# A change to a kernel

A Trainium2 kernel in raw Bass for eight cores. Each change is traced through the code before it is run; then its result is given, and at the end why.

## The inputs

From the reference program:

~~~python
D_MODEL = 1024
BATCH = 1
SEQ = 1024
DEPTH = 1
HEAD_DIM = 64
N_Q_HEADS = 8
N_KV_HEADS = 2
GROUP = N_Q_HEADS // N_KV_HEADS
WINDOW = 128
BLOCK = 128
ATTN_WIDTH = N_Q_HEADS * HEAD_DIM
KV_WIDTH = N_KV_HEADS * HEAD_DIM
CONV_WIDTH_CH = 512
CONV_TAPS = 3
MIX_WIDTH = ATTN_WIDTH + CONV_WIDTH_CH
IN_WIDTH = ATTN_WIDTH + 2 * KV_WIDTH + 3 * CONV_WIDTH_CH
D_FF = 2816
EPS = 1e-6
NEG_INF = -1e30
kernel_name = "hybrid_swa_sink_shortconv_convffn"
_drawn_inputs = setup_inputs
def setup_inputs(seed: int = 0) -> dict:
    key = jax.random.key(seed)
    ks = jax.random.split(key, 16)
    f = jnp.float32
    L = DEPTH
    def gain(k, n):
        return jnp.ones((L, n), f) + 0.05 * jax.random.normal(k, (L, n), f)
    return {
        "x": jax.random.normal(ks[0], (BATCH, SEQ, D_MODEL), f),
        "attn_norm_w": gain(ks[1], D_MODEL),
        "w_in": jax.random.normal(ks[2], (L, D_MODEL, IN_WIDTH), f) * D_MODEL ** -0.5,
        "q_norm_w": gain(ks[3], HEAD_DIM),
        "k_norm_w": gain(ks[4], HEAD_DIM),
        "sinks": 0.5 * jax.random.normal(ks[5], (L, N_Q_HEADS), f),
        "conv_mix_w": jax.random.normal(ks[6], (L, CONV_TAPS, CONV_WIDTH_CH), f) * CONV_TAPS ** -0.5,
        "attn_out_norm_w": gain(ks[7], ATTN_WIDTH),
        "conv_out_norm_w": gain(ks[8], CONV_WIDTH_CH),
        "w_out": jax.random.normal(ks[9], (L, MIX_WIDTH, D_MODEL), f) * MIX_WIDTH ** -0.5,
        "ffn_norm_w": gain(ks[10], D_MODEL),
        "w_up": jax.random.normal(ks[11], (L, D_MODEL, 2 * D_FF), f) * D_MODEL ** -0.5,
        "ffn_conv_w": jax.random.normal(ks[12], (L, CONV_TAPS, 2 * D_FF), f) * CONV_TAPS ** -0.5,
        "w_down": jax.random.normal(ks[13], (L, D_FF, D_MODEL), f) * D_FF ** -0.5,
    }
def setup_inputs(seed=0):
    import zlib
    import numpy as np
    out = dict(_drawn_inputs(seed))
    spreads = {}
    factors = {'sinks': 8.0}
    for name, (base, spread) in spreads.items():
        noise = np.random.default_rng([zlib.crc32(name.encode()), seed]).standard_normal(out[name].shape)
        drawn = base * np.exp(spread * noise) if base else spread * noise
        out[name] = __import__('jax').numpy.asarray(drawn.astype(out[name].dtype))
    for name, factor in factors.items():
        out[name] = (out[name] * factor).astype(out[name].dtype)
    return out
~~~

## The kernel

This version passes the check below.

~~~python
import numpy as np
import concourse.bass as bass
from concourse import mybir
from contextlib import ExitStack
P = 128
CORES = 8
F32 = mybir.dt.float32
F32R = mybir.dt.float32r
ALU = mybir.AluOpType
ACT = mybir.ActivationFunctionType
D = 1024
SEQ = 1024
OWN = SEQ // CORES
HD = 64
NQ = 8
NKV = 2
GROUP = NQ // NKV
WINDOW = 128
CONV = 512
FF = 2816
TAPS = 3
EPS = 1e-6
NEG = -1e30
KT = D // P
NC = CONV // P
NF = FF // P
LOOK = TAPS - 1
FW = OWN + LOOK
CW = OWN + 2 * LOOK
BACK = LOOK + WINDOW - 1
KW = OWN + BACK
F0 = KW - FW
C0 = KW - CW
G_X = 0
G_F = G_X + KT
G_Q = G_F + KT
G_K = G_Q + 1
G_A = G_K + 1
G_C = G_A + GROUP
T_MIX = G_C + NC
T_FF = T_MIX + NC * TAPS
SINK = T_FF + 2 * NF * TAPS
SINK_H = SINK + NQ
NCOEF = SINK_H + NKV
IDENT = 0
MASK = IDENT + P
MASK_H = MASK + 2 * P
NCONST = MASK_H + BACK
TILE_K, TILE_V, TILE_Q, TILE_C = 0, 1, 2, 2 + GROUP
N_IN = TILE_C + 3 * NC
N_OUT = KT
TILE_OUT = N_IN
TILE_UP = TILE_OUT + N_OUT
CHUNK = 2 * KT * P
SLOTS = 8
OUT_PARTS = [slice(0, 512), slice(512, 768), slice(768, D)]
LAG = 2
RING = LAG + 2
def chunk_order():
    order = [("tiles", t) for t in range(0, TILE_UP, 2)]
    for i in range(NF // 2):
        order += [("tiles", TILE_UP + 4 * i), ("tiles", TILE_UP + 4 * i + 2), ("down", 2 * i)]
    return order
ORDER = chunk_order()
CHUNK_OF = {key: n for n, key in enumerate(ORDER)}
def build(nc):
    x_in_d = nc.dram_tensor("x_cols", (P, KT, KW), F32, kind="ExternalInput").ap()
    coef_d = nc.dram_tensor("coef", (P, NCOEF), F32, kind="ExternalInput").ap()
    const_d = nc.dram_tensor("const", (P, NCONST), F32, kind="ExternalInput").ap()
    w_d = nc.dram_tensor("weights", (len(ORDER), P, CHUNK), F32, kind="ExternalInput").ap()
    out_d = nc.dram_tensor("out_rows", (OWN, D), F32, kind="ExternalOutput").ap()
    with ExitStack() as ctx:
        def sem(name):
            return ctx.enter_context(nc.semaphore(name))
        def sbuf(name, shape, dt=F32):
            return ctx.enter_context(nc.sbuf_tensor(name, shape, dt))
        ring = [sbuf(f"ring{i}", [P, CHUNK]) for i in range(SLOTS)]
        coef = sbuf("coef_sb", [P, NCOEF])
        const = sbuf("const_sb", [P, NCONST])
        ones = sbuf("ones", [P, P])
        head_ones = sbuf("head_ones", [P, P])
        eps = sbuf("eps", [P, 1])
        q_gain = sbuf("q_gain", [P, 1])
        xT = sbuf("xT", [P, KT, KW])
        xg = sbuf("xg", [P, KT, KW])
        xsq = sbuf("xsq", [P, KT, KW])
        x_sum = sbuf("x_sum", [P, KW])
        ln_x = sbuf("ln_x", [P, KW])
        r_x = sbuf("r_x", [P, KW])
        r_xx = sbuf("r_xx", [P, KW])
        k_raw = sbuf("k_raw", [P, KW])
        k_sq = sbuf("k_sq", [P, KW])
        vT = sbuf("vT", [P, KW])
        v_tok = sbuf("v_tok", [P, 3, P])
        q_raw = sbuf("q_raw", [P, GROUP, FW])
        q_sq = sbuf("q_sq", [P, GROUP, FW])
        ln_k = sbuf("ln_k", [P, KW])
        r_k = sbuf("r_k", [P, KW])
        ln_q = sbuf("ln_q", [P, GROUP, FW])
        r_q = sbuf("r_q", [P, GROUP, FW])
        kn = sbuf("kn", [P, KW])
        qn = sbuf("qn", [P, GROUP, FW])
        qn_h = sbuf("qn_h", [P, LOOK * GROUP])
        prob = sbuf("prob", [P, NQ, 2 * P])
        probT = sbuf("probT", [P, 4, GROUP * P])
        mx = sbuf("mx", [P, NQ])
        top = sbuf("top", [P, NQ])
        negm = sbuf("negm", [P, NQ])
        sd = sbuf("sd", [P, NQ])
        es = sbuf("es", [P, NQ])
        den = sbuf("den", [P, NQ])
        dsum = sbuf("dsum", [P, NQ])
        rden = sbuf("rden", [P, NQ])
        HR = LOOK * GROUP
        prob_h = sbuf("prob_h", [HR, NKV, BACK])
        probT_h = sbuf("probT_h", [P, 2 * NKV, HR])
        mx_h = sbuf("mx_h", [HR, NKV])
        top_h = sbuf("top_h", [HR, NKV])
        negm_h = sbuf("negm_h", [HR, NKV])
        sd_h = sbuf("sd_h", [HR, NKV])
        es_h = sbuf("es_h", [HR, NKV])
        den_h = sbuf("den_h", [HR, NKV])
        dsum_h = sbuf("dsum_h", [HR, NKV])
        rden_h = sbuf("rden_h", [HR, NKV])
        aT = sbuf("aT", [P, GROUP, FW])
        a_sq = sbuf("a_sq", [P, GROUP, FW])
        a_pair = sbuf("a_pair", [P, 2, FW])
        ln_a = sbuf("ln_a", [P, FW])
        r_a = sbuf("r_a", [P, FW])
        c_sb = sbuf("c_sb", [P, 2, CW])
        cu = sbuf("cu", [P, 2, CW])
        cacc = sbuf("cacc", [P, 2, FW])
        y = sbuf("y", [P, NC, FW])
        y_sq = sbuf("y_sq", [P, NC, FW])
        y_sum = sbuf("y_sum", [P, FW])
        ln_c = sbuf("ln_c", [P, FW])
        r_c = sbuf("r_c", [P, FW])
        mix = sbuf("mix", [P, KT, FW])
        x1 = sbuf("x1", [P, KT, FW])
        x1g = sbuf("x1g", [P, KT, FW])
        x1_sq = sbuf("x1_sq", [P, KT, FW])
        x1_sum = sbuf("x1_sum", [P, FW])
        ln_f = sbuf("ln_f", [P, FW])
        r_f = sbuf("r_f", [P, FW])
        z = sbuf("z", [P, 2, FW])
        acc_g = sbuf("acc_g", [P, 2, OWN])
        acc_u = sbuf("acc_u", [P, 2, OWN])
        silu_g = sbuf("silu_g", [P, 2, OWN])
        gated = sbuf("gated", [P, 2, OWN])
        act_hi = sbuf("act_hi", [P, RING, OWN], F32R)
        act_lo = sbuf("act_lo", [P, RING, OWN], F32R)
        wd_hi = sbuf("wd_hi", [P, RING, D], F32R)
        wd_lo = sbuf("wd_lo", [P, RING, D], F32R)
        out_sb = prob[:, :, :].rearrange("p h s -> p (h s)")[:, 0:D]
        ident = const[:, IDENT:IDENT + P]
        bank = [ctx.enter_context(nc.psum_tensor(f"bank{i}", [P, 512], F32)) for i in range(8)]
        PROJ = bank[0:3]
        SC = bank[3:7]
        MISC = bank[7]
        PV = [SC[0], SC[2]]
        OUT_BANK = [3, 4, 7, 0, 1, 2, 3, 4]
        UP = bank[0:5]
        SUM_F = bank[5]
        DOWN = bank[6:8]
        TURNED_UP = 4
        TURNED = [UP[(2 * NF - 1 - TURNED_UP) % len(UP)], SUM_F]
        slot_in = [sem(f"slot_in{i}") for i in range(SLOTS)]
        k_tile_in = [sem(f"k_tile_in{i}") for i in range(2)]
        x_in = [sem(f"x_in{i}") for i in range(KT // 2)]
        coef_in = sem("coef_in")
        const_in = sem("const_in")
        out_stored = sem("out_stored")
        set_up = sem("set_up")
        ones_set = sem("ones_set")
        q_gain_set = sem("q_gain_set")
        x_gained = sem("x_gained")
        x_squared = sem("x_squared")
        x_added = sem("x_added")
        x_summed = sem("x_summed")
        x_ln = sem("x_ln")
        x_rms = sem("x_rms")
        rxx_out = sem("rxx_out")
        tile_done = sem("tile_done")
        proj_read = sem("proj_read")
        v_turned = sem("v_turned")
        v_out = sem("v_out")
        k_squared = sem("k_squared")
        q_squared = sem("q_squared")
        qk_summed = sem("qk_summed")
        qk_ln = sem("qk_ln")
        qk_rms = sem("qk_rms")
        qk_normed = sem("qk_normed")
        scores_done = sem("scores_done")
        masked = sem("masked")
        shift = sem("shift")
        exps = sem("exps")
        denom = sem("denom")
        divided = sem("divided")
        prob_turned = sem("prob_turned")
        probT_out = sem("probT_out")
        pv_done = [sem(f"pv_done{n}") for n in range(3)]
        attn_out = sem("attn_out")
        attn_squared = sem("attn_squared")
        attn_added = sem("attn_added")
        attn_summed = sem("attn_summed")
        attn_ln = sem("attn_ln")
        attn_rms = sem("attn_rms")
        mix_attn_out = sem("mix_attn_out")
        conv_chain = sem("conv_chain")
        y_squared = sem("y_squared")
        y_added = sem("y_added")
        y_summed = sem("y_summed")
        y_ln = sem("y_ln")
        y_rms = sem("y_rms")
        mix_conv_out = sem("mix_conv_out")
        x1_out = sem("x1_out")
        x1_gained = sem("x1_gained")
        x1_squared = sem("x1_squared")
        x1_added = sem("x1_added")
        x1_summed = sem("x1_summed")
        x1_ln = sem("x1_ln")
        x1_rms = sem("x1_rms")
        z_out = sem("z_out")
        ff_chain = sem("ff_chain")
        silu_out = sem("silu_out")
        gated_out = sem("gated_out")
        act_hi_out = sem("act_hi_out")
        act_lo_out = sem("act_lo_out")
        wd_hi_out = sem("wd_hi_out")
        wd_lo_out = sem("wd_lo_out")
        down_done = sem("down_done")
        out_done = sem("out_done")
        x1_turned = sem("x1_turned")
        residual_out = sem("residual_out")
        out_copied = [sem(f"out_copied{n}") for n in range(len(OUT_PARTS))]
        def col(c):
            return coef[:, c:c + 1]
        def loaded(key):
            n = CHUNK_OF[key]
            return ring[n % SLOTS], slot_in[n % SLOTS], 16 * (n // SLOTS + 1)
        def conv_tile(j, part):
            return TILE_C + 3 * j + part
        block = ctx.enter_context(nc.Block())
        @block.sync
        def _(sp):
            quarter = CHUNK // 4
            for i in range(2):
                for j in range(2):
                    k = 4 * i + 2 * j
                    sp.dma_start(xT[:, k:k + 2, :], x_in_d[:, k:k + 2, :]).then_inc(x_in[2 * i + j], 16)
                part = slice(i * quarter, (i + 1) * quarter)
                sp.dma_start(ring[0][:, part], w_d[0][:, part]).then_inc(k_tile_in[i], 16)
            sp.dma_start(ring[0][:, 2 * quarter:CHUNK], w_d[0][:, 2 * quarter:CHUNK]).then_inc(slot_in[0], 16)
            for n in range(1, len(ORDER)):
                if n == 2:
                    sp.dma_start(const[:, :], const_d).then_inc(const_in, 16)
                if n >= SLOTS:
                    kind, first = ORDER[n - SLOTS]
                    if kind == "tiles":
                        sp.wait_ge(tile_done, first + 2)
                    else:
                        sp.wait_ge(wd_hi_out, first + 2)
                        sp.wait_ge(wd_lo_out, first + 2)
                sp.dma_start(ring[n % SLOTS][:, :], w_d[n]).then_inc(slot_in[n % SLOTS], 16)
            for n in (1, 2):
                sp.wait_ge(out_copied[n], 1)
                sp.dma_start(out_d[:, OUT_PARTS[n]], out_sb[:, OUT_PARTS[n]]).then_inc(out_stored, 16)
            sp.wait_ge(out_stored, 16 * len(OUT_PARTS))
        @block.gpsimd
        def _(pool):
            pool.memset(eps[:, :], EPS)
            pool.memset(head_ones[:, :], 0.0).then_inc(set_up, 1)
            pool.wait_ge(set_up, 1)
            for h in range(2):
                pool.memset(head_ones[HD * h:HD * (h + 1), HD * h:HD * (h + 1)], 1.0).then_inc(set_up, 1)
            def add_attn_squares(g):
                pool.wait_ge(attn_squared, g + 1)
                pool.tensor_tensor(a_pair[:, g, :], a_sq[:, 2 * g, :], a_sq[:, 2 * g + 1, :], ALU.add).then_inc(attn_added, 1)
            for j in range(1, NC):
                if j == NC - 2:
                    for g in range(2):
                        add_attn_squares(g)
                pool.wait_ge(y_squared, j + 1)
                if j >= 2:
                    pool.wait_ge(y_added, j - 1)
                before = y_sq[:, 0, :] if j == 1 else y_sum[:, :]
                pool.tensor_tensor(y_sum[:, :], before, y_sq[:, j, :], ALU.add).then_inc(y_added, 1)
            for m in range(KT):
                pool.wait_ge(x1_out, m + 1)
                pool.tensor_tensor(x1_sq[:, m, :], x1[:, m, :], x1[:, m, :], ALU.mult).then_inc(x1_squared, 1)
                if m == 0:
                    continue
                pool.wait_ge(x1_squared, m + 1)
                if m >= 2:
                    pool.wait_ge(x1_added, m - 1)
                before = x1_sq[:, 0, :] if m == 1 else x1_sum[:, :]
                pool.tensor_tensor(x1_sum[:, :], before, x1_sq[:, m, :], ALU.add).then_inc(x1_added, 1)
        @block.scalar
        def _(act):
            act.dma_start(coef[:, :], coef_d).then_inc(coef_in, 16)
            nc.scalar.preload_act_table_set("natural_log_exp_and_others")
            def rsqrt_ln(dst, total, width, done):
                act.activation(dst, total, ACT.Ln, bias=eps[:, 0:1], scale=1.0 / width).then_inc(done, 1)
            def rsqrt_exp(dst, ln, done):
                act.activation(dst, ln, ACT.Exp, scale=-0.5).then_inc(done, 1)
            for i in range(KT // 2):
                act.wait_ge(x_in[i], 16)
                act.activation(xsq[:, 2 * i:2 * i + 2, :], xT[:, 2 * i:2 * i + 2, :], ACT.Square).then_inc(x_squared, 1)
            act.wait_ge(set_up, 3)
            act.wait_ge(x_summed, 1)
            rsqrt_ln(ln_x[:, :], MISC[:, 0:KW], D, x_ln)
            act.wait_ge(x_ln, 1)
            rsqrt_exp(r_x[:, :], ln_x[:, :], x_rms)
            act.wait_ge(proj_read, TILE_K + 1)
            act.activation(k_sq[:, :], k_raw[:, :], ACT.Square).then_inc(k_squared, 1)
            act.wait_ge(v_turned, 1)
            act.activation(v_tok[:, :, :], MISC[:, 0:3 * P].rearrange("p (s e) -> p s e", e=P),
                           ACT.Copy).then_inc(v_out, 1)
            for j in range(GROUP):
                act.wait_ge(proj_read, TILE_Q + j + 1)
                act.activation(q_sq[:, j, :], q_raw[:, j, :], ACT.Square).then_inc(q_squared, 1)
            act.wait_ge(qk_summed, 1)
            rsqrt_ln(ln_k[:, :], SC[0][:, 0:KW], HD, qk_ln)
            for j in range(GROUP):
                act.wait_ge(qk_summed, j + 2)
                src = SC[j + 1] if j < 3 else MISC
                rsqrt_ln(ln_q[:, j, :], src[:, 0:FW], HD, qk_ln)
            act.wait_ge(qk_ln, 1)
            rsqrt_exp(r_k[:, :], ln_k[:, :], qk_rms)
            act.wait_ge(qk_ln, 1 + GROUP)
            rsqrt_exp(r_q[:, :, :], ln_q[:, :, :], qk_rms)
            def probT_copy(f):
                act.wait_ge(prob_turned, f + 1)
                act.activation(probT[:, f, :], SC[f][:, :], ACT.Copy).then_inc(probT_out, 1)
            for g in range(NKV):
                act.wait_ge(shift, 3 * g + 3)
                for h in range(GROUP * g, GROUP * (g + 1)):
                    act.activation(prob[:, h, :], prob[:, h, :], ACT.Exp, bias=negm[:, h:h + 1],
                                   accum_out=den[:, h:h + 1])
                cols = slice(GROUP * g, GROUP * (g + 1))
                act.activation(es[:, cols], sd[:, cols], ACT.Exp).then_inc(exps, 1)
            act.wait_ge(shift, 9)
            for g in range(NKV):
                act.activation(prob_h[:, g, :], prob_h[:, g, :], ACT.Exp, bias=negm_h[:, g:g + 1],
                               accum_out=den_h[:, g:g + 1])
            act.activation(es_h[:, :], sd_h[:, :], ACT.Exp).then_inc(exps, 1)
            for j in range(2):
                act.wait_ge(conv_chain, 5 * j + 5)
                act.activation(y_sq[:, j, :], y[:, j, :], ACT.Square).then_inc(y_squared, 1)
            for f in range(4):
                probT_copy(f)
            act.wait_ge(prob_turned, 5)
            act.activation(probT_h[:, :, :], MISC[:, 264:264 + 4 * HR].rearrange("p (s r) -> p s r", r=HR),
                           ACT.Copy).then_inc(probT_out, 1)
            def attn_copy(g):
                act.wait_ge(pv_done[g], 1)
                act.activation(aT[:, 2 * g:2 * g + 2, LOOK:FW], PV[g][:, 0:2 * P].rearrange("p (j t) -> p j t", t=OWN),
                               ACT.Copy).then_inc(attn_out, 1)
            def attn_square(g):
                act.wait_ge(attn_out, g + 2)
                act.activation(a_sq[:, 2 * g:2 * g + 2, :], aT[:, 2 * g:2 * g + 2, :], ACT.Square).then_inc(attn_squared, 1)
            attn_copy(0)
            act.wait_ge(pv_done[2], 1)
            act.activation(aT[:, :, 0:LOOK], MISC[:, 0:HR].rearrange("p (q j) -> p j q", j=GROUP),
                           ACT.Copy).then_inc(attn_out, 1)
            attn_square(0)
            attn_copy(1)
            attn_square(1)
            act.wait_ge(conv_chain, 5 * 2 + 5)
            act.activation(y_sq[:, 2, :], y[:, 2, :], ACT.Square).then_inc(y_squared, 1)
            act.wait_ge(attn_summed, 1)
            rsqrt_ln(ln_a[:, :], SC[1][:, 0:FW], NQ * HD, attn_ln)
            act.wait_ge(attn_ln, 1)
            rsqrt_exp(r_a[:, :], ln_a[:, :], attn_rms)
            act.wait_ge(conv_chain, 5 * NC)
            act.activation(y_sq[:, NC - 1, :], y[:, NC - 1, :], ACT.Square).then_inc(y_squared, 1)
            act.wait_ge(y_summed, 1)
            rsqrt_ln(ln_c[:, :], SC[3][:, 0:FW], CONV, y_ln)
            act.wait_ge(y_ln, 1)
            rsqrt_exp(r_c[:, :], ln_c[:, :], y_rms)
            for m in range(KT):
                act.wait_ge(x1_out, m + 1)
                act.activation(x1g[:, m, :], x1[:, m, :], ACT.Copy, scale=col(G_F + m)).then_inc(x1_gained, 1)
            act.wait_ge(x1_summed, 1)
            rsqrt_ln(ln_f[:, :], SUM_F[:, 0:FW], D, x1_ln)
            act.wait_ge(x1_ln, 1)
            rsqrt_exp(r_f[:, :], ln_f[:, :], x1_rms)
            def round_down(f):
                src, came, value = loaded(("down", f - f % 2))
                act.wait_ge(came, value)
                if f >= RING:
                    act.wait_ge(down_done, f - RING + 1)
                act.activation(wd_hi[:, f % RING, :], src[:, (f % 2) * D:(f % 2 + 1) * D],
                               ACT.Copy).then_inc(wd_hi_out, 1)
            round_down(0)
            for f in range(NF):
                if f < NF - 1:
                    round_down(f + 1)
                act.wait_ge(ff_chain, 6 * f + 3)
                if f >= 2:
                    act.wait_ge(gated_out, f - 1)
                act.activation(silu_g[:, f % 2, :], acc_g[:, f % 2, :], ACT.Silu).then_inc(silu_out, 1)
                act.wait_ge(gated_out, f + 1)
                act.activation(act_hi[:, f % RING, :], gated[:, f % 2, :], ACT.Copy).then_inc(act_hi_out, 1)
            for n in range(2):
                act.wait_ge(x1_turned, n + 1)
                act.activation(out_sb[:, n * 512:(n + 1) * 512], TURNED[n][:, :], ACT.Copy).then_inc(residual_out, 1)
            act.wait_ge(out_copied[0], 1)
            act.dma_start(out_d[:, OUT_PARTS[0]], out_sb[:, OUT_PARTS[0]]).then_inc(out_stored, 16)
        @block.tensor
        def _(pe):
            def product(out, key, t, rhs, first=0, last=KT, before=None):
                w, came, value = loaded(key)
                in_parts = key == ("tiles", 0) and t == 0
                if not in_parts:
                    pe.wait_ge(came, value)
                for k in range(first, last):
                    if in_parts and k % (KT // 2) == 0:
                        pe.wait_ge(k_tile_in[k // (KT // 2)], 16)
                    if before:
                        before(k)
                    mm = pe.matmul(out, w[:, (t * KT + k) * P:(t * KT + k + 1) * P], rhs(k),
                                   start=k == 0, stop=k == KT - 1)
                return mm
            def project(n, between=None):
                start = F0 if TILE_Q <= n < TILE_C or (n >= TILE_C and (n - TILE_C) % 3 == 2) else \
                    C0 if n >= TILE_C else 0
                if n >= 3:
                    pe.wait_ge(proj_read, n - 2)
                def before(k):
                    if n == 0:
                        pe.wait_ge(x_gained, k + 1)
                    if between:
                        between(k)
                product(PROJ[n % 3][:, 0:KW - start], ("tiles", n - n % 2), n % 2,
                        lambda k: xg[:, k, start:KW], before=before).then_inc(tile_done, 1)
            def turn(g):
                pe.wait_ge(divided, g + 1)
                for s in range(2):
                    for i in range(4):
                        mm = pe.transpose(SC[2 * g + s][:, i * P:(i + 1) * P],
                                          prob[:, 4 * g + i, s * P:(s + 1) * P], ident)
                    mm.then_inc(prob_turned, 1)
            def attend(g):
                pe.wait_ge(probT_out, 2 * g + 2)
                for s in range(2):
                    for kv in range(NKV):
                        rows = slice(HD * kv, HD * (kv + 1))
                        mm = pe.matmul(PV[g][rows, 0:2 * P], v_tok[:, 1 + s, rows],
                                       probT[:, 2 * g + s, 2 * kv * P:2 * (kv + 1) * P], start=s == 0, stop=s == 1)
                mm.then_inc(pv_done[g], 1)
            pe.wait_ge(ones_set, 1)
            for _ in range(24):
                pe.matmul(PROJ[2][:, 0:P], ones[:, :], ones[:, :], start=True, stop=True)
            project(TILE_K)
            def sum_squares(k):
                if k == 1:
                    pe.wait_ge(x_added, KT // 2)
                    pe.matmul(MISC[:, 0:KW], ones[:, :], x_sum[:, :], start=True, stop=True).then_inc(x_summed, 1)
            project(TILE_V, sum_squares)
            project(TILE_Q)
            pe.wait_ge(const_in, 16)
            pe.wait_ge(proj_read, TILE_V + 1)
            for s, first in enumerate((0, 1, 1 + P)):
                mm = pe.transpose(MISC[:, s * P:(s + 1) * P], vT[:, first:first + P], ident)
            mm.then_inc(v_turned, 1)
            for j in range(1, GROUP):
                project(TILE_Q + j)
            project(conv_tile(0, 0))
            pe.wait_ge(set_up, 3)
            pe.wait_ge(k_squared, 1)
            pe.matmul(SC[0][:, 0:KW], head_ones[:, :], k_sq[:, :], start=True, stop=True).then_inc(qk_summed, 1)
            for j in range(GROUP):
                pe.wait_ge(q_squared, j + 1)
                if j == 3:
                    pe.wait_ge(v_out, 1)
                pe.matmul((SC[j + 1] if j < 3 else MISC)[:, 0:FW], head_ones[:, :], q_sq[:, j, :],
                          start=True, stop=True).then_inc(qk_summed, 1)
            project(conv_tile(0, 1))
            project(conv_tile(0, 2))
            pe.wait_ge(qk_normed, 2)
            for g in range(2):
                for i in range(2):
                    for kv in range(NKV):
                        rows = slice(HD * kv, HD * (kv + 1))
                        mm = pe.matmul(SC[2 * g + kv][:, i * 2 * P:(i + 1) * 2 * P], qn[rows, 2 * g + i, LOOK:FW],
                                       kn[rows, 1:KW], start=True, stop=True)
                mm.then_inc(scores_done, 1)
            pe.wait_ge(qk_normed, 3)
            def score_back(kv):
                rows = slice(HD * kv, HD * (kv + 1))
                pe.matmul(MISC[0:HR, kv * BACK:(kv + 1) * BACK], qn_h[rows, :], kn[rows, 0:BACK],
                          start=True, stop=True).then_inc(scores_done, 1)
            def score_other_back(k):
                if k == 2:
                    pe.wait_ge(scores_done, 3)
                    score_back(1)
            score_back(0)
            project(conv_tile(1, 0), score_other_back)
            for part in (1, 2):
                project(conv_tile(1, part))
            project(conv_tile(2, 0))
            turn(0)
            project(conv_tile(2, 1))
            turn(1)
            attend(0)
            pe.wait_ge(divided, 3)
            for kv in range(NKV):
                for q in range(LOOK):
                    at = 264 + (kv * LOOK + q) * HR
                    mm = pe.transpose(MISC[:, at:at + HR], prob_h[:, kv, q:q + P], ident[0:HR, 0:HR])
            mm.then_inc(prob_turned, 1)
            project(conv_tile(2, 2))
            pe.wait_ge(probT_out, 5)
            for kv in range(NKV):
                rows = slice(HD * kv, HD * (kv + 1))
                for q in range(LOOK):
                    mm = pe.matmul(MISC[rows, GROUP * q:GROUP * (q + 1)], v_tok[:, q, rows],
                                   probT_h[:, kv * LOOK + q, GROUP * q:GROUP * (q + 1)], start=True, stop=True)
            mm.then_inc(pv_done[2], 1)
            attend(1)
            project(conv_tile(3, 0))
            for g in range(2):
                pe.wait_ge(attn_added, g + 1)
                mm = pe.matmul(SC[1][:, 0:FW], ones[:, :], a_pair[:, g, :], start=g == 0, stop=g == 1)
            mm.then_inc(attn_summed, 1)
            project(conv_tile(3, 1))
            project(conv_tile(3, 2))
            def mixer(m, first, last):
                return product(bank[OUT_BANK[m]][:, 0:FW], ("tiles", TILE_OUT + m - m % 2), m % 2,
                               lambda k: mix[:, k, :], first, last)
            AHEAD = 6
            for m in range(AHEAD):
                if m == 0:
                    pe.wait_ge(mix_attn_out, GROUP)
                if m == 3:
                    pe.wait_ge(y_added, NC - 1)
                    pe.matmul(SC[3][:, 0:FW], ones[:, :], y_sum[:, :], start=True, stop=True).then_inc(y_summed, 1)
                    pe.wait_ge(proj_read, N_IN)
                mixer(m, 0, GROUP)
            pe.wait_ge(mix_conv_out, NC)
            for m in range(AHEAD):
                mixer(m, GROUP, KT).then_inc(tile_done, 1)
            for m in range(AHEAD, KT):
                pe.wait_ge(x1_out, m - AHEAD + 1)
                mixer(m, 0, KT).then_inc(tile_done, 1)
            def up(n):
                if n >= len(UP):
                    pe.wait_ge(z_out, n - len(UP) + 1)
                def gained(k):
                    if n == 0:
                        pe.wait_ge(x1_gained, k + 1 if k < KT - 1 else KT)
                if n == 0:
                    pe.wait_ge(x1_out, AHEAD)
                product(UP[n % len(UP)][:, 0:FW], ("tiles", TILE_UP + n - n % 2), n % 2, lambda k: x1g[:, k, :],
                        before=gained).then_inc(tile_done, 1)
            def down(f, halves=(0, 1)):
                pe.wait_ge(act_lo_out, f + 1)
                pe.wait_ge(wd_lo_out, f + 1)
                r = f % RING
                for n in halves:
                    cols = slice(n * 512, (n + 1) * 512)
                    for i, (a, w) in enumerate(((act_hi, wd_hi), (act_hi, wd_lo), (act_lo, wd_hi))):
                        mm = pe.matmul(DOWN[n][:, :], a[:, r, :], w[:, r, cols], start=f == 0 and i == 0,
                                       stop=f == NF - 1 and i == 2)
                    if f == NF - 1:
                        mm.then_inc(out_done, 1)
                    elif n == 1:
                        mm.then_inc(down_done, 1)
            def turn_mixed():
                for n in range(2):
                    if n == 0:
                        pe.wait_ge(z_out, 2 * NF - TURNED_UP)
                    for i in range(KT // 2):
                        mm = pe.transpose(TURNED[n][:, i * P:(i + 1) * P], x1[:, KT // 2 * n + i, LOOK:FW], ident)
                    mm.then_inc(x1_turned, 1)
            for f in range(NF):
                up(2 * f)
                if f == 0:
                    pe.wait_ge(x1_added, KT - 1)
                    pe.matmul(SUM_F[:, 0:FW], ones[:, :], x1_sum[:, :], start=True, stop=True).then_inc(x1_summed, 1)
                up(2 * f + 1)
                if f >= LAG:
                    down(f - LAG)
            turn_mixed()
            for n in range(2):
                for f in range(NF - LAG, NF):
                    down(f, (n,))
        @block.vector
        def _(dve):
            dve.memset(ones[:, :], 1.0).then_inc(ones_set, 1)
            dve.wait_ge(coef_in, 16)
            def add_x_squares(i):
                dve.wait_ge(x_squared, i + 1)
                if i >= 2:
                    dve.wait_ge(x_added, i - 1)
                dve.tensor_tensor(xsq[:, 0:2, :], xsq[:, 0:2, :], xsq[:, 2 * i:2 * i + 2, :], ALU.add).then_inc(x_added, 1)
            for i in range(KT // 2):
                dve.wait_ge(x_in[i], 16)
                for k in (2 * i, 2 * i + 1):
                    dve.tensor_scalar(xg[:, k, :], xT[:, k, :], col(G_X + k), None, ALU.mult).then_inc(x_gained, 1)
                if i >= 2:
                    add_x_squares(i - 1)
            add_x_squares(KT // 2 - 1)
            dve.wait_ge(x_added, KT // 2 - 1)
            dve.tensor_tensor(x_sum[:, :], xsq[:, 0, :], xsq[:, 1, :], ALU.add).then_inc(x_added, 1)
            dve.tensor_scalar(q_gain[:, :], col(G_Q), float(HD) ** -0.5, None, ALU.mult).then_inc(q_gain_set, 1)
            dve.wait_ge(x_rms, 1)
            dve.tensor_tensor(r_xx[:, :], r_x[:, :], r_x[:, :], ALU.mult).then_inc(rxx_out, 1)
            def take(n, dst, factor):
                dve.wait_ge(tile_done, n + 1)
                src = PROJ[n % 3][:, 0:factor.free_size()]
                dve.tensor_tensor(dst, src, factor, ALU.mult).then_inc(proj_read, 1)
            def take_c(j):
                if j == 0:
                    dve.wait_ge(rxx_out, 1)
                take(conv_tile(j, 0), c_sb[:, j % 2, :], r_xx[:, C0:KW])
            def take_u(j):
                dve.wait_ge(proj_read, conv_tile(j, 0) + 1)
                take(conv_tile(j, 1), cu[:, j % 2, :], c_sb[:, j % 2, :])
            def convolve(j):
                taps = [col(T_MIX + TAPS * j + i) for i in range(TAPS)]
                acc, src = cacc[:, j % 2, :], cu[:, j % 2, :]
                dve.wait_ge(proj_read, conv_tile(j, 1) + 1)
                dve.tensor_scalar(acc, src[:, 2:2 + FW], taps[2], None, ALU.mult).then_inc(conv_chain, 1)
                for i in (1, 0):
                    dve.wait_ge(conv_chain, 5 * j + 2 - i)
                    dve.scalar_tensor_tensor(acc, src[:, i:i + FW], taps[i], acc, ALU.mult, ALU.add).then_inc(conv_chain, 1)
                dve.wait_ge(conv_chain, 5 * j + 3)
                dve.tensor_tensor(acc, acc, r_x[:, F0:KW], ALU.mult).then_inc(conv_chain, 1)
            def take_b(j):
                n = conv_tile(j, 2)
                dve.wait_ge(tile_done, n + 1)
                dve.wait_ge(conv_chain, 5 * j + 4)
                dve.tensor_tensor(y[:, j, :], PROJ[n % 3][:, 0:FW], cacc[:, j % 2, :], ALU.mult).then_inc(conv_chain, 1)
                dve.wait_ge(conv_chain, 5 * j + 5)
                dve.sem_inc(proj_read, 1)
            def shifts(n, m_, t_, nm_, s_, sink):
                dve.wait_ge(masked, n + 1)
                dve.tensor_tensor(t_, m_, sink, ALU.max).then_inc(shift, 1)
                dve.wait_ge(shift, 3 * n + 1)
                dve.tensor_scalar(nm_, t_, -1.0, None, ALU.mult).then_inc(shift, 1)
                dve.tensor_tensor(s_, sink, t_, ALU.subtract).then_inc(shift, 1)
            def mask_max(g):
                dve.wait_ge(scores_done, g + 1)
                for h in range(GROUP * g, GROUP * (g + 1)):
                    mm = dve.tensor_tensor_reduce(out=prob[:, h, :], in0=SC[h // 2][:, (h % 2) * 2 * P:(h % 2 + 1) * 2 * P],
                                                  in1=const[:, MASK:MASK + 2 * P], scale=1.0, scalar=-3e38,
                                                  op0=ALU.add, op1=ALU.max, accum_out=mx[:, h:h + 1])
                mm.then_inc(masked, 1)
                cols = slice(GROUP * g, GROUP * (g + 1))
                shifts(g, mx[:, cols], top[:, cols], negm[:, cols], sd[:, cols],
                       coef[:, SINK + GROUP * g:SINK + GROUP * (g + 1)])
            def mask_max_h():
                dve.wait_ge(scores_done, 4)
                for g in range(NKV):
                    mm = dve.tensor_tensor_reduce(out=prob_h[:, g, :], in0=MISC[0:HR, g * BACK:(g + 1) * BACK],
                                                  in1=const[0:HR, MASK_H:MASK_H + BACK], scale=1.0, scalar=-3e38,
                                                  op0=ALU.add, op1=ALU.max, accum_out=mx_h[:, g:g + 1])
                mm.then_inc(masked, 1)
                shifts(2, mx_h[:, :], top_h[:, :], negm_h[:, :], sd_h[:, :], coef[0:HR, SINK_H:SINK_H + NKV])
            def reciprocals(n, d_, e_, s_, r_):
                dve.wait_ge(exps, n + 1)
                dve.tensor_tensor(s_, d_, e_, ALU.add).then_inc(denom, 1)
                dve.wait_ge(denom, 2 * n + 1)
                dve.reciprocal(r_, s_).then_inc(denom, 1)
                dve.wait_ge(denom, 2 * n + 2)
            def divide(g):
                cols = slice(GROUP * g, GROUP * (g + 1))
                reciprocals(g, den[:, cols], es[:, cols], dsum[:, cols], rden[:, cols])
                for h in range(GROUP * g, GROUP * (g + 1)):
                    mm = dve.tensor_scalar(prob[:, h, :], prob[:, h, :], rden[:, h:h + 1], None, ALU.mult)
                mm.then_inc(divided, 1)
            def divide_h():
                reciprocals(2, den_h[:, :], es_h[:, :], dsum_h[:, :], rden_h[:, :])
                for g in range(NKV):
                    mm = dve.tensor_scalar(prob_h[:, g, :], prob_h[:, g, :], rden_h[:, g:g + 1], None, ALU.mult)
                mm.then_inc(divided, 1)
            take(TILE_K, k_raw[:, :], r_x[:, :])
            take(TILE_V, vT[:, :], r_x[:, :])
            for j in range(GROUP):
                take(TILE_Q + j, q_raw[:, j, :], r_x[:, F0:KW])
            take_c(0)
            take_u(0)
            dve.wait_ge(qk_rms, 1)
            dve.scalar_tensor_tensor(kn[:, :], k_raw[:, :], col(G_K), r_k[:, :], ALU.mult, ALU.mult).then_inc(qk_normed, 1)
            dve.wait_ge(qk_rms, 2)
            dve.wait_ge(q_gain_set, 1)
            flat = lambda t: t[:, :, :].rearrange("p j t -> p (j t)")
            dve.scalar_tensor_tensor(flat(qn), flat(q_raw), q_gain[:, 0:1], flat(r_q),
                                     ALU.mult, ALU.mult).then_inc(qk_normed, 1)
            dve.scalar_tensor_tensor(qn_h[:, :].rearrange("p (q j) -> p j q", j=GROUP), q_raw[:, :, 0:LOOK], q_gain[:, 0:1],
                                     r_q[:, :, 0:LOOK], ALU.mult, ALU.mult).then_inc(qk_normed, 1)
            convolve(0)
            take_b(0)
            dve.wait_ge(const_in, 16)
            for g in range(NKV):
                mask_max(g)
            mask_max_h()
            take_c(1)
            take_u(1)
            convolve(1)
            divide(0)
            take_b(1)
            divide(1)
            divide_h()
            for j in range(2, NC):
                take_c(j)
                if j == NC - 1:
                    dve.wait_ge(attn_rms, 1)
                    for i in range(GROUP):
                        dve.scalar_tensor_tensor(mix[:, i, :], aT[:, i, :], col(G_A + i), r_a[:, :],
                                                 ALU.mult, ALU.mult).then_inc(mix_attn_out, 1)
                take_u(j)
                convolve(j)
                take_b(j)
            dve.wait_ge(y_rms, 1)
            for i in range(NC):
                dve.scalar_tensor_tensor(mix[:, GROUP + i, :], y[:, i, :], col(G_C + i), r_c[:, :],
                                         ALU.mult, ALU.mult).then_inc(mix_conv_out, 1)
            for m in range(KT):
                dve.wait_ge(tile_done, TILE_OUT + m + 1)
                dve.tensor_tensor(x1[:, m, :], bank[OUT_BANK[m]][:, 0:FW], xT[:, m, F0:KW], ALU.add).then_inc(x1_out, 1)
            def ff_convolve(n):
                f, s = n // 2, n % 2
                zt, acc = z[:, s, :], (acc_g, acc_u)[s][:, f % 2, :]
                taps = [col(T_FF + TAPS * (f + s * NF) + i) for i in range(TAPS)]
                dve.wait_ge(tile_done, TILE_UP + n + 1)
                dve.tensor_tensor(zt, UP[n % len(UP)][:, 0:FW], r_f[:, :], ALU.mult).then_inc(z_out, 1)
                dve.wait_ge(z_out, n + 1)
                dve.tensor_scalar(acc, zt[:, 2:2 + OWN], taps[2], None, ALU.mult).then_inc(ff_chain, 1)
                for i in (1, 0):
                    dve.wait_ge(ff_chain, 3 * n + 2 - i)
                    dve.scalar_tensor_tensor(acc, zt[:, i:i + OWN], taps[i], acc, ALU.mult, ALU.add).then_inc(ff_chain, 1)
            dve.wait_ge(x1_rms, 1)
            def down_rest(f):
                src, _, _ = loaded(("down", f - f % 2))
                dve.wait_ge(wd_hi_out, f + 1)
                dve.tensor_tensor(wd_lo[:, f % RING, :], src[:, (f % 2) * D:(f % 2 + 1) * D],
                                  wd_hi[:, f % RING, :].bitcast(F32), ALU.subtract).then_inc(wd_lo_out, 1)
            down_rest(0)
            for f in range(NF):
                ff_convolve(2 * f)
                ff_convolve(2 * f + 1)
                dve.wait_ge(silu_out, f + 1)
                dve.wait_ge(ff_chain, 6 * f + 6)
                dve.tensor_tensor(gated[:, f % 2, :], silu_g[:, f % 2, :], acc_u[:, f % 2, :], ALU.mult).then_inc(gated_out, 1)
                if f < NF - 1:
                    down_rest(f + 1)
                dve.wait_ge(act_hi_out, f + 1)
                dve.tensor_tensor(act_lo[:, f % RING, :], gated[:, f % 2, :], act_hi[:, f % RING, :].bitcast(F32),
                                  ALU.subtract).then_inc(act_lo_out, 1)
            dve.wait_ge(residual_out, 2)
            for n, part in enumerate(OUT_PARTS):
                half = part.start // 512
                dve.wait_ge(out_done, half + 1)
                dve.tensor_tensor(out_sb[:, part], DOWN[half][:, part.start - 512 * half:part.stop - 512 * half],
                                  out_sb[:, part], ALU.add).then_inc(out_copied[n], 1)
def weight_chunks(w_in, w_out, w_up, w_down):
    attn = NQ * HD
    heads = lambda j: [h * HD + d for h in (j, GROUP + j) for d in range(HD)]
    width = NKV * HD
    cols = [list(range(attn, attn + width)), list(range(attn + width, attn + 2 * width))]
    cols += [heads(j) for j in range(GROUP)]
    base = attn + 2 * width
    for j in range(NC):
        for part in (1, 2, 0):
            first = base + part * CONV + j * P
            cols.append(list(range(first, first + P)))
    tiles = [w_in[:, c] for c in cols]
    rows = [r for j in range(GROUP) for r in heads(j)] + list(range(attn, attn + CONV))
    w_out = w_out[rows]
    tiles += [w_out[:, m * P:(m + 1) * P] for m in range(KT)]
    for f in range(NF):
        tiles += [w_up[:, s * FF + f * P:s * FF + (f + 1) * P] for s in range(2)]
    chunks = np.empty((len(ORDER), P, CHUNK), np.float32)
    for n, (kind, first) in enumerate(ORDER):
        if kind == "tiles":
            pair = np.stack(tiles[first:first + 2])
            chunks[n] = pair.reshape(2, KT, P, P).transpose(2, 0, 1, 3).reshape(P, CHUNK)
        else:
            pair = w_down[first * P:(first + 2) * P]
            chunks[n] = pair.reshape(2, P, D).transpose(1, 0, 2).reshape(P, CHUNK)
    return chunks
def constants(core):
    table = np.zeros((P, NCONST), np.float32)
    table[:, IDENT:IDENT + P] = np.eye(P, dtype=np.float32)
    q, s = np.arange(P)[:, None], np.arange(2 * P)[None, :]
    rel = q + P - s
    seen = (rel >= 0) & (rel < WINDOW) & (core * OWN + s - P >= 0)
    table[:, MASK:MASK + 2 * P] = np.where(seen, 0.0, NEG)
    for r in range(LOOK * GROUP):
        rel = (r // GROUP - LOOK) - (np.arange(BACK) - BACK)
        seen = (rel >= 0) & (rel < WINDOW) & (core * OWN + np.arange(BACK) - BACK >= 0)
        table[r, MASK_H:MASK_H + BACK] = np.where(seen, 0.0, NEG)
    return table
def coefficients(attn_norm_w, ffn_norm_w, q_norm_w, k_norm_w, attn_out_norm_w, conv_out_norm_w,
                 conv_mix_w, ffn_conv_w, sinks):
    table = np.zeros((P, NCOEF), np.float32)
    table[:, G_X:G_X + KT] = attn_norm_w.reshape(KT, P).T
    table[:, G_F:G_F + KT] = ffn_norm_w.reshape(KT, P).T
    table[:, G_Q] = np.tile(q_norm_w, 2)
    table[:, G_K] = np.tile(k_norm_w, 2)
    table[:, G_A:G_A + GROUP] = attn_out_norm_w.reshape(NKV, GROUP, HD).transpose(0, 2, 1).reshape(P, GROUP)
    table[:, G_C:G_C + NC] = conv_out_norm_w.reshape(NC, P).T
    table[:, T_MIX:T_MIX + NC * TAPS] = conv_mix_w.reshape(TAPS, NC, P).transpose(2, 1, 0).reshape(P, NC * TAPS)
    table[:, T_FF:T_FF + 2 * NF * TAPS] = ffn_conv_w.reshape(TAPS, 2 * NF, P).transpose(2, 1, 0).reshape(P, -1)
    order = [GROUP * kv + 2 * g + i for g in range(2) for kv in range(NKV) for i in range(2)]
    table[:, SINK:SINK + NQ] = np.broadcast_to(sinks[order], (P, NQ))
    for r in range(LOOK * GROUP):
        table[r, SINK_H:SINK_H + NKV] = sinks.reshape(NKV, GROUP)[:, r % GROUP]
    return table
def kernel(x, attn_norm_w, w_in, q_norm_w, k_norm_w, sinks, conv_mix_w, attn_out_norm_w,
           conv_out_norm_w, w_out, ffn_norm_w, w_up, ffn_conv_w, w_down):
    import concourse.bacc as bacc
    from concourse.bass_utils import run_bass_kernel_spmd
    take = lambda a: np.asarray(a)[0]
    chunks = weight_chunks(take(w_in), take(w_out), take(w_up), take(w_down))
    coef = coefficients(take(attn_norm_w), take(ffn_norm_w), take(q_norm_w), take(k_norm_w),
                        take(attn_out_norm_w), take(conv_out_norm_w), take(conv_mix_w), take(ffn_conv_w), take(sinks))
    padded = np.concatenate([np.zeros((BACK, D), np.float32), take(x)])
    in_maps = []
    for core in range(CORES):
        rows = padded[core * OWN:core * OWN + KW]
        cols = np.ascontiguousarray(rows.T.reshape(KT, P, KW).transpose(1, 0, 2))
        in_maps.append({"x_cols": cols, "coef": coef, "const": constants(core), "weights": chunks})
    nc = bacc.Bacc("TRN2", target_bir_lowering=False, num_devices=1)
    build(nc)
    r = run_bass_kernel_spmd(nc, in_maps, core_ids=list(range(CORES)))
    return np.concatenate([r.results[core]["out_rows"] for core in range(CORES)])[None]
~~~

## The check

Each version is built for the chip and then run in the instruction-level simulator with its race detector on. The run must end, and the outputs must be finite and agree with the reference within bounds. A version can fail by a data race, a semaphore race, a deadlock, NaN or inf, wrong values, a read of memory that it has not written, or a refusal by the build. The simulator fills memory that was never written with NaN and refuses most reads of bytes that still belong to an earlier tile. The race detector takes semaphore waits and drains, with what follows from them, as order. Queue order serves between TensorE's matmuls and transposes, except in the row-tile case below; on another engine it does not order a compute instruction's write after an earlier compute instruction's read, whatever the distance. It also counts as data races, when nothing orders them, two engines on one PSUM bank and 32-partition quadrant, reads included; two matmuls from different row tiles of one tiling mode into one bank and quadrant; and two Pool instructions in which different Q7 cores both read or both write the same 16 partitions, the cores being counted from each operand's start partition. A wait on an engine's compute instruction covers its earlier compute instructions. Most reads of SBUF or PSUM bytes last written under another tensor's name are refused, padding included.

## Change 1, to the kernel above

~~~diff
--- before.py
+++ after.py
@@ -89,11 +89,16 @@
         r_x = sbuf("r_x", [P, KW])
         r_xx = sbuf("r_xx", [P, KW])
         k_raw = sbuf("k_raw", [P, KW])
-        k_sq = sbuf("k_sq", [P, KW])
+        k_sq = sbuf("k_sq", [P, KW + 1])
+        k_sq_hi = sbuf("k_sq_hi", [P, KW + 1], F32R)
+        k_sq_lo = sbuf("k_sq_lo", [P, KW + 1], F32R)
         vT = sbuf("vT", [P, KW])
         v_tok = sbuf("v_tok", [P, 3, P])
         q_raw = sbuf("q_raw", [P, GROUP, FW])
         q_sq = sbuf("q_sq", [P, GROUP, FW])
+        q_sq_hi = sbuf("q_sq_hi", [P, GROUP, FW], F32R)
+        q_sq_lo = sbuf("q_sq_lo", [P, GROUP, FW], F32R)
+        head_ones_r = sbuf("head_ones_r", [P, P], F32R)
         ln_k = sbuf("ln_k", [P, KW])
         r_k = sbuf("r_k", [P, KW])
         ln_q = sbuf("ln_q", [P, GROUP, FW])
@@ -138,7 +143,7 @@
         mix = sbuf("mix", [P, KT, FW])
         x1 = sbuf("x1", [P, KT, FW])
         x1g = sbuf("x1g", [P, KT, FW])
-        x1_sq = sbuf("x1_sq", [P, KT, FW])
+        x1_sq = xsq[:, :, 0:FW]
         x1_sum = sbuf("x1_sum", [P, FW])
         ln_f = sbuf("ln_f", [P, FW])
         r_f = sbuf("r_f", [P, FW])
@@ -186,6 +191,9 @@
         v_out = sem("v_out")
         k_squared = sem("k_squared")
         q_squared = sem("q_squared")
+        qk_sq_hi = sem("qk_sq_hi")
+        qk_sq_lo = sem("qk_sq_lo")
+        head_ones_rounded = sem("head_ones_rounded")
         qk_summed = sem("qk_summed")
         qk_ln = sem("qk_ln")
         qk_rms = sem("qk_rms")
@@ -273,13 +281,18 @@
             pool.wait_ge(set_up, 1)
             for h in range(2):
                 pool.memset(head_ones[HD * h:HD * (h + 1), HD * h:HD * (h + 1)], 1.0).then_inc(set_up, 1)
+            pool.memset(k_sq[:, KW:KW + 1], 0.0).then_inc(set_up, 1)
             def add_attn_squares(g):
                 pool.wait_ge(attn_squared, g + 1)
                 pool.tensor_tensor(a_pair[:, g, :], a_sq[:, 2 * g, :], a_sq[:, 2 * g + 1, :], ALU.add).then_inc(attn_added, 1)
+            def join_attn_pairs():
+                pool.wait_ge(attn_added, 2)
+                pool.tensor_tensor(a_pair[:, 0, :], a_pair[:, 0, :], a_pair[:, 1, :], ALU.add).then_inc(attn_added, 1)
             for j in range(1, NC):
                 if j == NC - 2:
                     for g in range(2):
                         add_attn_squares(g)
+                    join_attn_pairs()
                 pool.wait_ge(y_squared, j + 1)
                 if j >= 2:
                     pool.wait_ge(y_added, j - 1)
@@ -306,28 +319,33 @@
             for i in range(KT // 2):
                 act.wait_ge(x_in[i], 16)
                 act.activation(xsq[:, 2 * i:2 * i + 2, :], xT[:, 2 * i:2 * i + 2, :], ACT.Square).then_inc(x_squared, 1)
-            act.wait_ge(set_up, 3)
+            act.wait_ge(set_up, 4)
+            act.activation(head_ones_r[:, :], head_ones[:, :], ACT.Copy).then_inc(head_ones_rounded, 1)
             act.wait_ge(x_summed, 1)
             rsqrt_ln(ln_x[:, :], MISC[:, 0:KW], D, x_ln)
             act.wait_ge(x_ln, 1)
             rsqrt_exp(r_x[:, :], ln_x[:, :], x_rms)
             act.wait_ge(proj_read, TILE_K + 1)
-            act.activation(k_sq[:, :], k_raw[:, :], ACT.Square).then_inc(k_squared, 1)
+            act.activation(k_sq[:, 0:KW], k_raw[:, :], ACT.Square).then_inc(k_squared, 1)
+            act.wait_ge(k_squared, 1)
+            act.activation(k_sq_hi[:, :], k_sq[:, :], ACT.Copy).then_inc(qk_sq_hi, 1)
             act.wait_ge(v_turned, 1)
             act.activation(v_tok[:, :, :], MISC[:, 0:3 * P].rearrange("p (s e) -> p s e", e=P),
                            ACT.Copy).then_inc(v_out, 1)
             for j in range(GROUP):
                 act.wait_ge(proj_read, TILE_Q + j + 1)
                 act.activation(q_sq[:, j, :], q_raw[:, j, :], ACT.Square).then_inc(q_squared, 1)
+                if j % 2 == 1:
+                    act.wait_ge(q_squared, j + 1)
+                    act.activation(q_sq_hi[:, j - 1:j + 1, :], q_sq[:, j - 1:j + 1, :], ACT.Copy).then_inc(qk_sq_hi, 1)
             act.wait_ge(qk_summed, 1)
             rsqrt_ln(ln_k[:, :], SC[0][:, 0:KW], HD, qk_ln)
-            for j in range(GROUP):
-                act.wait_ge(qk_summed, j + 2)
-                src = SC[j + 1] if j < 3 else MISC
-                rsqrt_ln(ln_q[:, j, :], src[:, 0:FW], HD, qk_ln)
+            for i in range(2):
+                act.wait_ge(qk_summed, i + 2)
+                rsqrt_ln(ln_q[:, 2 * i:2 * i + 2, :], SC[i + 1][:, 0:2 * FW].rearrange("p (j t) -> p j t", t=FW), HD, qk_ln)
             act.wait_ge(qk_ln, 1)
             rsqrt_exp(r_k[:, :], ln_k[:, :], qk_rms)
-            act.wait_ge(qk_ln, 1 + GROUP)
+            act.wait_ge(qk_ln, 3)
             rsqrt_exp(r_q[:, :, :], ln_q[:, :, :], qk_rms)
             def probT_copy(f):
                 act.wait_ge(prob_turned, f + 1)
@@ -467,16 +485,24 @@
             for j in range(1, GROUP):
                 project(TILE_Q + j)
             project(conv_tile(0, 0))
-            pe.wait_ge(set_up, 3)
-            pe.wait_ge(k_squared, 1)
-            pe.matmul(SC[0][:, 0:KW], head_ones[:, :], k_sq[:, :], start=True, stop=True).then_inc(qk_summed, 1)
-            for j in range(GROUP):
-                pe.wait_ge(q_squared, j + 1)
-                if j == 3:
-                    pe.wait_ge(v_out, 1)
-                pe.matmul((SC[j + 1] if j < 3 else MISC)[:, 0:FW], head_ones[:, :], q_sq[:, j, :],
-                          start=True, stop=True).then_inc(qk_summed, 1)
-            project(conv_tile(0, 1))
+            pe.wait_ge(head_ones_rounded, 1)
+            pe.wait_ge(qk_sq_hi, 1)
+            pe.wait_ge(qk_sq_lo, 1)
+            for i, part in enumerate((k_sq_hi, k_sq_lo)):
+                mm = pe.matmul(SC[0][:, 0:KW + 1], head_ones_r[:, :], part[:, :], start=i == 0, stop=i == 1)
+            mm.then_inc(qk_summed, 1)
+            def sum_q_pair(p):
+                pe.wait_ge(qk_sq_hi, p + 2)
+                pe.wait_ge(qk_sq_lo, p + 2)
+                for i, part in enumerate((q_sq_hi, q_sq_lo)):
+                    mm = pe.matmul(SC[p + 1][:, 0:2 * FW], head_ones_r[:, :],
+                                   part[:, 2 * p:2 * p + 2, :].rearrange("p j t -> p (j t)"), start=i == 0, stop=i == 1)
+                mm.then_inc(qk_summed, 1)
+            def sum_last_pair(k):
+                if k == 2:
+                    sum_q_pair(1)
+            sum_q_pair(0)
+            project(conv_tile(0, 1), sum_last_pair)
             project(conv_tile(0, 2))
             pe.wait_ge(qk_normed, 2)
             for g in range(2):
@@ -520,10 +546,8 @@
             mm.then_inc(pv_done[2], 1)
             attend(1)
             project(conv_tile(3, 0))
-            for g in range(2):
-                pe.wait_ge(attn_added, g + 1)
-                mm = pe.matmul(SC[1][:, 0:FW], ones[:, :], a_pair[:, g, :], start=g == 0, stop=g == 1)
-            mm.then_inc(attn_summed, 1)
+            pe.wait_ge(attn_added, 3)
+            pe.matmul(SC[1][:, 0:FW], ones[:, :], a_pair[:, 0, :], start=True, stop=True).then_inc(attn_summed, 1)
             project(conv_tile(3, 1))
             project(conv_tile(3, 2))
             def mixer(m, first, last):
@@ -676,10 +700,20 @@
                 for g in range(NKV):
                     mm = dve.tensor_scalar(prob_h[:, g, :], prob_h[:, g, :], rden_h[:, g:g + 1], None, ALU.mult)
                 mm.then_inc(divided, 1)
+            def q_rest(p):
+                pair = slice(2 * p, 2 * p + 2)
+                dve.wait_ge(qk_sq_hi, p + 2)
+                dve.tensor_tensor(q_sq_lo[:, pair, :], q_sq[:, pair, :], q_sq_hi[:, pair, :].bitcast(F32),
+                                  ALU.subtract).then_inc(qk_sq_lo, 1)
             take(TILE_K, k_raw[:, :], r_x[:, :])
             take(TILE_V, vT[:, :], r_x[:, :])
+            dve.wait_ge(qk_sq_hi, 1)
+            dve.tensor_tensor(k_sq_lo[:, :], k_sq[:, :], k_sq_hi[:, :].bitcast(F32), ALU.subtract).then_inc(qk_sq_lo, 1)
             for j in range(GROUP):
                 take(TILE_Q + j, q_raw[:, j, :], r_x[:, F0:KW])
+                if j == 2:
+                    q_rest(0)
+            q_rest(1)
             take_c(0)
             take_u(0)
             dve.wait_ge(qk_rms, 1)
~~~

### Trace

1. The hunks, in order.
- Buffers: `k_sq` grows to KW+1 = 258 columns. New F32R buffers are `k_sq_hi`, `k_sq_lo`, `q_sq_hi`, `q_sq_lo` and `head_ones_r`.
- `x1_sq` becomes a view of `xsq`.
- New semaphores: `qk_sq_hi`, `qk_sq_lo`, `head_ones_rounded`.
- Pool: one more memset, on `k_sq[:, 257:258]`, raising `set_up` to 4; `join_attn_pairs` adds into `a_pair[:, 0, :]`, with `attn_added` reaching 3.
- ACT: wait for `set_up` 4, a rounded copy of `head_ones`, rounded copies of the squares, and two Ln on q pairs in SC[1] and SC[2].
- PE: F32R hi/lo sums into SC[0], SC[1], SC[2]; the `v_out` wait is gone; one matmul makes `attn_summed`.
- DVE: subtractions for the k remainder and two q remainders.

2. Space, per partition. The running sum is 65536 for the rings, 69340 after coef, const, ones, head_ones, eps and q_gain, and 94012 after the three x buffers. It is 122968 after `qn`, 140864 after the halo softmax buffers, 155976 after the convolution buffers, 170016 after `r_f`, and 179248 after `act_lo`. With the `wd` buffers, 32768, it is 212016. The Trainium skill (SBUF) gives about 208 KiB usable, which is 212992. Does padding break it? Rounding every buffer to 32 bytes adds 56 (eps, q_gain), 192 (eight 8-byte buffers), 44 (coef, const), 252 (nine of 1028), 72 (three of 1032), 24 (`prob_h`), 48 (three of 1040) and 192 (eight of 520), or 880. The total is 212896, which leaves 96 bytes. It fits, tightly.

3. `x1_sq = xsq[:, :, 0:FW]`. Old users are ACT squares, DVE additions, and the DVE read for `x_sum`. Pool writes only after `pool.wait_ge(x1_out, m + 1)`, a DVE increment far later on that engine, and DVE itself waited on `x_squared`. The wait covers the old accesses. The tensor name stays `xsq`, and each slice is written before Pool reads it behind `x1_squared`. Closed.

4. Pool's start. The stream is memset eps (start partition 0), memset head_ones (start 0), wait `set_up` 1, memset h=0 on partitions 0-63 (start 0), memset h=1 on partitions 64-127 (start 64), and the new `pool.memset(k_sq[:, KW:KW + 1], 0.0)` on 0-127 (start 0). No wait stands between the last two. Is that pair clean?
Cores are counted from each operand's start partition. For h=1, core 0 takes 64-79, core 1 takes 80-95, core 2 takes 96-111 and core 3 takes 112-127. For the new memset, partitions 64-79 belong to core 4, up to 112-127 on core 7. So different cores write the same 16-partition groups in both instructions. The stated rule counts two Pool instructions with different cores both writing the same 16 partitions; it does not ask for the same bytes.

5. Is anything else ordering that pair? The only Pool wait so far is `pool.wait_ge(set_up, 1)`, met by the full head_ones memset. The increments on h=1 and on the new memset are awaited only by ACT at 4. The Trainium skill (GPSIMD) says consecutive Pool instructions are no barrier between Q7 cores. The pair stays unordered on every schedule. Before the change, h=0 and h=1 wrote disjoint partitions, and the next Pool instruction waited on ACT work that lay behind `set_up` 3. So this adjacency is new.

6. `set_up` itself: four increments, with a final wait for 4, so all must land. The wait for 1 can be met only by the first increment, since the others are issued after it. No semaphore race.

7. K path. ACT squares into columns 0:257, waits `k_squared` 1, and copies all 258 columns to hi. Column 257 is the memset's, ordered by `set_up` 4. DVE waits `qk_sq_hi` 1 and subtracts; PE waits for hi 1, lo 1 and `head_ones_rounded`. The F32R buffers are written by ACT Copy or DVE subtract with F32R output, as `act_hi` and `act_lo` are. The moving width is 258 and the output fits one bank. Every value is written first.

8. Q path. ACT copies pair 0 after j=1 (hi=2) and pair 1 after j=3 (hi=3). DVE calls `q_rest(0)` after take Q2 and `q_rest(1)` after Q3. Could it cycle? While DVE waits for hi 2, ACT needs `v_turned` and `proj_read` 4. PE's turn needs `proj_read` 2 and const, both available, and DVE has already taken Q1. For hi 3, ACT needs `proj_read` 6, given by take Q3. PE's tile 7 pauses at k=2 for lo 3, and DVE needs only tile 5 before that. No cycle.

9. Sums. The pair width is 260 columns, at most 512. The inner group goes to bank 5 while tile 7 accumulates in bank 1, so neither clears the other's bits. `qk_summed` reaches 3, with ACT waiting for 1, 2 and 3; `qk_ln` reaches 3, and the r_q Exp waits for 3.

10. The removed `v_out` wait: does the next MISC writer overtake ACT's read? `score_back(0)` waits `qk_normed` 3, behind DVE's `qk_rms` 2, behind an ACT instruction after the v copy. The chain orders it. `v_tok` is read behind `probT_out`, later still on ACT.

11. `join_attn_pairs` waits `attn_added` 2, then rewrites `a_pair[:, 0, :]`; PE waits for 3. Both operands start at partition 0. ACT supplies both attention squares before y square 2, so Pool's place in the loop does not block.

12. Arithmetic: hi plus remainder through exact ones keeps precision close to fp32, and the extra column is zero and unread. No wrong values are visible.

13. Weighing: dependencies, counts and values close, and space closes narrowly. The fault is the unordered pair on Pool, the h=1 memset from partition 64 followed by the full-height `k_sq` memset, where cores 0-3 and 4-7 both write partitions 64-127. It needs no timing luck. The remaining doubt is whether the detector limits that rule to overlapping bytes. The forecast is a data race.

Verdict before the run: it fails with a data race (chance of passing: 27 in 100).

### Result

The version was refused by the build.

~~~text
AssertionError: ran out of SBUF while allocating tensor wd_lo (dt.float32r[128, 4, 1024]); need 16384B, have 16320B (base=213024, top=229344)
  line 862, in kernel: build(nc)
  line 158, in build: wd_lo = sbuf("wd_lo", [P, RING, D], F32R)
  line 76, in sbuf: return ctx.enter_context(nc.sbuf_tensor(name, shape, dt))
~~~

## Trying a fix

The message says that `wd_lo`, the last SBUF tensor, needs 16384 bytes per partition and has 16320, from base=213024 to top=229344: 64 too few. Step 2 counts 212896 padded bytes, 196512 before `wd_lo`, so the base lies 16512 above them; 212992 is too generous a limit. The F32R buffers add 1056 + 1056 + 2080 + 2080 + 512 = 6784 bytes, and dropping `x1_sq` returns only 4160. A repair must free 64 bytes. `a_sq` has the shape of `q_sq` and a later life, so sharing its storage frees 2080 and keeps the new sums. Separately, step 4's Pool pair needs order: the `k_sq` memset from partition 0 must wait for `set_up` 3, since the h=1 memset starts at partition 64.

~~~diff
--- before.py
+++ after.py
@@ -129,5 +129,5 @@
         rden_h = sbuf("rden_h", [HR, NKV])
         aT = sbuf("aT", [P, GROUP, FW])
-        a_sq = sbuf("a_sq", [P, GROUP, FW])
+        a_sq = q_sq
         a_pair = sbuf("a_pair", [P, 2, FW])
         ln_a = sbuf("ln_a", [P, FW])
@@ -282,4 +282,5 @@
             for h in range(2):
                 pool.memset(head_ones[HD * h:HD * (h + 1), HD * h:HD * (h + 1)], 1.0).then_inc(set_up, 1)
+            pool.wait_ge(set_up, 3)
             pool.memset(k_sq[:, KW:KW + 1], 0.0).then_inc(set_up, 1)
             def add_attn_squares(g):
~~~

Space closes with 2016 bytes left. The attention squares reach `q_sq` only after `pv_done`, which lies behind `divided`; DVE increments that after both `q_rest` reads, which themselves waited for ACT's rounded copies. The Pool wait needs three increments issued before it, and the fourth follows it, so it can neither block nor race. The remaining risk is a fault in the F32R sums or in the `xsq` view that the refusal hid. Chance of passing: 86 in 100.

The patched version passed the check.

The run confirms that the program builds and passes with both edits; it was not run on a chip. Sharing `q_sq` cures the overflow and gives up only the separate `a_sq` buffer, since existing waits already order the two uses. The added `set_up` wait makes the `k_sq` memset wait for the h=1 memset. No run tried either edit alone, so the Pool race and the need for that wait are not proven.

## Why change 1 failed

The rule that decides is that each tensor must end by the builder's top, and it comes from the message; the skill page gives only about 208 KiB. Before the change the same rounding gives 210272 bytes, which left 2560 of the likely 212832. That slack alone protected `wd_lo`, and the net growth of 2624 exceeds it. The added Pool wait frees no SBUF, so it plays no part in curing the refusal.

On a chip. The build refuses this version, so no program exists and nothing reaches a chip.

The trace in hindsight. Step 2 went wrong at its close: "which leaves 96 bytes. It fits, tightly." A recount confirms its raw sum of 212016, its padding of 880 and its total of 212896. The limit was the error. It turned "about 208 KiB usable" into exactly 212992, although the page's figure is approximate.

The message's top is 32 bytes below 224 KiB (229376), and its base implies a likely start 128 bytes past 16 KiB. These 160 bytes turn a spare 96 into a shortage of 64. The exact boundary is a builder fact and is not printed in the code. The printed sizes did show a margin too thin to close on, and step 13 still said that space closes narrowly. It also ranked a race above a build refusal, which comes before any simulation.

Steps 4 and 5 rest on the stated core rule. Their race between the h=1 memset and the `k_sq` memset was never run, because the build stopped first and the patched version has a wait at that pair.

To carry over. When a change adds SBUF tensors and the padded total comes within a few hundred bytes of an approximate limit, treat the fit as open and rank the build's refusal first, because allocation is checked before any race. In this build, by the message and the 32-byte rounding, the tensors likely had 212832 bytes, 160 below 208 KiB.
